# A change to a kernel

A Trainium2 kernel in Tile for eight cores. Each change is traced through the code before it is run; then its result is given, and at the end why.

## The inputs

From the reference program:

~~~python
D_MODEL = 1024
BATCH = 1
SEQ = 128
DEPTH = 2
DEC_BATCH = 1
DEC_SEQ = 512
PAST_LEN = 128
GRID_W = 64
POOL_WINDOWS = (2, 4, 8, 16)
POOL_WIDTH = D_MODEL // 4
POOL_GROUP = POOL_WIDTH // len(POOL_WINDOWS)
HEAD_DIM = 64
N_HEADS = (D_MODEL // 2) // HEAD_DIM
N_KV_HEADS = 2
GQA_GROUP = N_HEADS // N_KV_HEADS
ATTN_WIDTH = N_HEADS * HEAD_DIM
KV_WIDTH = N_KV_HEADS * HEAD_DIM
WINDOW = 128
BLOCK = 128
ROPE_THETA = 10000.0
HY_WIDTH = D_MODEL - POOL_WIDTH - ATTN_WIDTH
HY_ORDER = 2
HY_EMB_DIM = 33
HY_FILTER_HIDDEN = 64
HY_MOD_SHIFT = 0.05
D_FF = 2816
IN_WIDTH = POOL_WIDTH + ATTN_WIDTH + 2 * KV_WIDTH + (HY_ORDER + 1) * HY_WIDTH
N_MOD = 9
NORM_EPS = 1e-6
NEG_INF = -1e30
kernel_name = "hybrid_pool_swa_hyena_diffusion_step"
F32 = jnp.float32
~~~

The reference program's inputs, by name, type and shape, before any split over the cores:

~~~text
x_prompt: bfloat16 [1, 128, 1024]
x_sample: bfloat16 [1, 512, 1024]
cache_k: bfloat16 [1, 2, 128, 2, 64]
cache_v: bfloat16 [1, 2, 128, 2, 64]
c: bfloat16 [1, 1024]
c_ctx: bfloat16 [1024]
ada_w: bfloat16 [2, 1024, 9216]
ada_b: bfloat16 [2, 9216]
norm_w: bfloat16 [2, 3, 1024]
ffn_wg: bfloat16 [2, 2, 1024, 2816]
ffn_wu: bfloat16 [2, 2, 1024, 2816]
ffn_wd: bfloat16 [2, 2, 2816, 1024]
w_in: bfloat16 [2, 1024, 1792]
w_out: bfloat16 [2, 1024, 1024]
pool_w: bfloat16 [2, 4, 64, 64]
pool_scale: bfloat16 [2, 256]
q_norm: bfloat16 [2, 64]
k_norm: bfloat16 [2, 64]
attn_sink: bfloat16 [2, 8]
hy_short_w: bfloat16 [2, 3, 768]
hy_short_b: bfloat16 [2, 768]
hy_f_w1: bfloat16 [2, 33, 64]
hy_f_b1: bfloat16 [2, 64]
hy_f_w2: bfloat16 [2, 64, 64]
hy_f_b2: bfloat16 [2, 64]
hy_f_w3: bfloat16 [2, 64, 1024]
hy_f_b3: bfloat16 [2, 1024]
hy_sin_freq: bfloat16 [2, 2, 64]
hy_decay: bfloat16 [2, 2, 256]
hy_bias: bfloat16 [2, 2, 256]
~~~

## The kernel

This version passes the check below. Parts that the changes do not touch are left out, as marked.

~~~python
import math
import numpy as np
import ml_dtypes
import concourse.bass as bass
import concourse.tile as tile
from concourse import mybir
BF = mybir.dt.bfloat16
HF = mybir.dt.float16
F32 = mybir.dt.float32
I32 = mybir.dt.int32
ALU = mybir.AluOpType
ACT = mybir.ActivationFunctionType
AX = mybir.AxisListType
ALL = ("core_a", "core_b", "hbm")
GROUPS = [list(range(8))]
bf16 = ml_dtypes.bfloat16
EPS = 1e-6
RMAGIC = float(0x5F3759DF)
def input_shard_spec():
    return {
        "c": (None, ALL),
        "c_ctx": (ALL,),
        "ada_w": (None, ALL, None),
        "ffn_wg": (None, None, None, ALL),
        "ffn_wu": (None, None, None, ALL),
        "ffn_wd": (None, None, ALL, None),
    }
def _rsqrt_poly():
    v = np.exp(np.linspace(0, np.log(4.0), 20001)).astype(np.float32)
    i = v.view(np.int32).astype(np.float64)
    y0 = np.rint(i * -0.5 + RMAGIC).astype(np.int32).view(np.float32).astype(np.float64)
    e = v * y0 * y0
    lo, hi = e.min(), e.max()
    k = 400
    x = 0.5 * (lo + hi) + 0.5 * (hi - lo) * np.cos(np.pi * (np.arange(k) + 0.5) / k)
    c2, c1, c0 = np.polyfit(x, x ** -0.5, 2, w=x ** 0.5)
    return float(c0), float(c1), float(c2)
def _tables():
    T = {}
    T["ident"] = np.eye(128).astype(bf16)
    T["ones"] = np.full((128, 128), 1.0 / 1024).astype(bf16)
    T["epsr"] = np.full((1, 256), 1.0).astype(bf16)
# ... lines 43 to 51 left out
    sin = np.zeros((512, 64))
    for h, pos in enumerate((t // 64, t % 64)):
        ang = pos[:, None] * inv[None, :]
        cos[:, h * 32:h * 32 + 16] = np.cos(ang)
# ... lines 56 to 61 left out
    for g, win in enumerate((2, 4, 8, 16)):
        for L in (512, 128):
            P = np.zeros((L, L))
# ... lines 65 to 77 left out
    for L, nm in ((512, "dft"), (128, "dftp")):
        n = 2 * L
        ang = 2 * np.pi * ((np.arange(L)[:, None] * np.arange(L)[None, :]) % n) / n
        C = np.cos(ang)
        S = np.sin(ang)
        S[:, 0] = (-1.0) ** np.arange(L)
        full = np.stack([C, S, S.T]).reshape(3, L // 128, 128, L).transpose(2, 0, 1, 3).reshape(128, -1)
        T[nm] = full.astype(bf16)
    z = []
    tr = []
# ... lines 88 to 102 left out
MANUAL = {mybir.EngineType.PE, mybir.EngineType.DVE, mybir.EngineType.Activation, mybir.EngineType.Pool}
class Stream:
    def __init__(self, name, cond, chunk, idx):
        self.name, self.cond, self.chunk, self.idx = name, cond, chunk, idx
        self.prio = 0
def kernel(tc, ins, outs):
    nc = tc.nc
    V, S, PE, SY, GP = nc.vector, nc.scalar, nc.tensor, nc.sync, nc.gpsimd
    c0, c1, c2 = _rsqrt_poly()
    sc2 = math.sqrt(c2)
    T = {k: nc.inline_tensor(v, name="tab_" + k) for k, v in _tables().items()}
# ... lines 114 to 118 left out
    with ExitStack() as es:
        cst = es.enter_context(tc.sbuf_pool(name="cst", bufs=1))
        wk = es.enter_context(tc.sbuf_pool(name="wk", bufs=2))
        ps = es.enter_context(tc.psum_pool(name="ps", bufs=2))
        def mx(shape, dt=F32, name="mx"):
            return ps.tile(shape, dt, name=name, tag="mx", bufs=4)
        def load(shape, dt, name, src, eng=None, tag=None, bufs=1, pool=None, **kw):
            t_ = (pool or cst).tile(shape, dt, name=name, tag=tag or name, bufs=bufs)
            (eng or SY).dma_start(out=t_[:] if "o" not in kw else kw["o"](t_), in_=src)
            return t_
        flip = [0]
        def evac(out, in_, scale=None, bias=None):
            flip[0] ^= 1
            if flip[0]:
                if scale is None and bias is None:
                    S.copy(out, in_)
                else:
                    S.activation(out, in_, ACT.Identity, scale=1.0 if scale is None else scale, bias=0.0 if bias is None else bias)
            else:
                if scale is None and bias is None:
                    V.tensor_copy(out, in_)
                elif bias is None:
                    V.tensor_scalar(out, in_, scale, None, ALU.mult)
                else:
                    V.tensor_scalar(out, in_, scale, bias, ALU.mult, ALU.add)
        def rsqrt(v_ap, p, n, nm, premul=1.0):
            y = wk.tile([128, n], F32, name="rs_y" + nm)
            a = wk.tile([128, n], F32, name="rs_a" + nm)
            e = wk.tile([128, n], F32, name="rs_e" + nm)
            r = wk.tile([128, n], F32, name="rs_r" + nm)
            V.tensor_scalar(y[:p].bitcast(I32), v_ap.bitcast(I32), -0.5, RMAGIC, ALU.mult, ALU.add)
            V.scalar_tensor_tensor(a[:p], y[:p], sc2, v_ap, ALU.mult, ALU.mult)
            V.tensor_tensor(e[:p], a[:p], y[:p], ALU.mult)
            V.scalar_tensor_tensor(a[:p], e[:p], c1 / sc2, e[:p], ALU.add, ALU.mult)
            V.scalar_tensor_tensor(r[:p], a[:p], c0, y[:p], ALU.add, ALU.mult)
            return r
        def coll(out, in_, stream, rearrange=None, repeat=None):
            with tc.collective(replica_groups=GROUPS, shared_outs=[out], sems=1, stream=stream) as cc:
                (recv,) = cc.sems
                inc = cc.remote_dma_broadcast_einops(out, in_, remote_sem=recv, rearrange=rearrange, repeat=repeat)
                cc.wait_inc(recv, inc, acquire=[out])
        cb = cst.tile([128, 2], BF, name="cb")
        S.dma_start(out=cb[:, 0:1], in_=ins["c_ctx"].rearrange("(p o) -> p o", o=1))
        S.dma_start(out=cb[:, 1:2], in_=ins["c"].rearrange("o p -> p o"))
        ident = load([128, 128], BF, "ident", T["ident"][:, :])
        identh = cst.tile([128, 128], HF, name="identh")
        V.tensor_copy(identh[:], ident[:])
        ada = [cst.tile([128, 9216], BF, name="ada0", tag="ada")]
        SY.dma_start(out=ada[0][:, 0:3072], in_=ins["ada_w"][0, :, 0:3072])
        xs = []
        for j in (0, 1):
            xs.append(load([128, 1024], BF, f"xs{j}", ins["x_sample"][0, 128 * j:128 * j + 128, :], pool=wk, tag=f"rcvS{j}"))
        st1 = cst.tile([128, 128], BF, name="st1")
        st2 = cst.tile([128, 128], BF, name="st2")
        V.memset(st1[:], 0.0)
        V.memset(st2[:], 0.0)
        SY.dma_start(out=st1[0:72, :], in_=ins["ada_b"][0].rearrange("(r f) -> r f", f=128))
        SY.dma_start(out=st1[72:120, :], in_=ins["norm_w"].rearrange("l i (r f) -> (l i r) f", f=128))
        wts = {}
        def load_ffn(l, i):
            g_ = load([128, 8, 352], BF, f"wg{l}{i}", ins["ffn_wg"][l, i].rearrange("(k p) f -> p k f", p=128), tag="wg", bufs=2)
            u_ = load([128, 8, 352], BF, f"wu{l}{i}", ins["ffn_wu"][l, i].rearrange("(k p) f -> p k f", p=128), tag="wu", bufs=2)
            d_ = cst.tile([128, 3, 1024], BF, name=f"wd{l}{i}", tag="wd", bufs=2)
            SY.dma_start(out=d_[:, 0:2, :], in_=ins["ffn_wd"][l, i, 0:256, :].rearrange("(k p) f -> p k f", p=128))
            SY.dma_start(out=d_[0:96, 2, :], in_=ins["ffn_wd"][l, i, 256:352, :])
            wts["f", l, i] = (g_, u_, d_)
        for j in (2, 3):
            xs.append(load([128, 1024], BF, f"xs{j}", ins["x_sample"][0, 128 * j:128 * j + 128, :], pool=wk, tag=f"rcvS{j}"))
        xs.append(load([128, 1024], BF, "xp", ins["x_prompt"][0], pool=wk, tag="rcvP"))
        load_ffn(0, 0)
        xo = wk.tile([80, 1024], BF, name="xo", tag="sndP", bufs=1)
        for j in range(4):
            SY.dma_start(out=xo[16 * j:16 * j + 16, :], in_=ins["x_sample"][0, bass.ds(pid * 16 + 128 * j, 16), :])
        SY.dma_start(out=xo[64:80, :], in_=ins["x_prompt"][0, bass.ds(pid * 16, 16), :])
        SY.dma_start(out=ada[0][:, 3072:9216], in_=ins["ada_w"][0, :, 3072:9216])
        ones = load([128, 128], BF, "ones", T["ones"][:, :])
        def load_win(l):
            wq = cst.tile([128, 8, 192], BF, name=f"wq{l}", tag="wq")
            wb = cst.tile([128, 8, 128], BF, name=f"wb{l}", tag="wb")
            wi = ins["w_in"][l].rearrange("(k p) f -> p k f", p=128)
            SY.dma_start(out=wb[:, :, 0:32], in_=wi[:, :, bass.ds(pid * 32, 32)])
            SY.dma_start(out=wb[:, :, 32:64], in_=wi[:, :, bass.ds(pid * 32 + 1536, 32)])
            SY.dma_start(out=wb[:, :, 64:96], in_=wi[:, :, bass.ds(pid * 32 + 1024, 32)])
            SY.dma_start(out=wb[:, :, 96:128], in_=wi[:, :, bass.ds(pid * 32 + 1280, 32)])
            SY.dma_start(out=wq[:, :, 0:64], in_=wi[:, :, bass.ds(pid * 64 + 256, 64)])
            SY.dma_start(out=wq[:, :, 64:128], in_=wi[:, :, bass.ds(kvh * 64 + 768, 64)])
            SY.dma_start(out=wq[:, :, 128:192], in_=wi[:, :, bass.ds(kvh * 64 + 896, 64)])
            wts["in", l] = (wq, wb)
        load_win(0)
        NR = 12
# ... lines 209 to 222 left out
        SY.dma_start(out=st2[0:72, :], in_=ins["ada_b"][1].rearrange("(r f) -> r f", f=128))
        mask = load([128, 256], BF, "mask", T["mask"][:, :])
        rope = load([128, 512], F32, "rope", T["rope"][:, :])
        zt = load([66, 640], BF, "zt", T["zt"][:, :])
        trow = load([128, 640], F32, "trow", T["trow"][0:1, :].partition_broadcast(128).rearrange("p o f -> p (o f)"))
        pair = load([128, 128], F32, "pair", T["pair"][:, :])
        fw1 = cst.tile([66, 2, 64], BF, name="fw1")
        fw2 = cst.tile([128, 2, 64], BF, name="fw2")
        fw3 = cst.tile([64, 2, 128], BF, name="fw3")
# ... lines 232 to 234 left out
        for l in range(2):
            SY.dma_start(out=fw3[:, l].rearrange("h (d c) -> h d c", d=4), in_=ins["hy_f_w3"][l].rearrange("h (d c) -> h d c", d=4)[:, :, bass.ds(pid * 32, 32)])
        dft = load([128, 3, 4, 512], BF, "dft", T["dft"][:, :].rearrange("p (a b c) -> p a b c", a=3, b=4))
        dftp = load([128, 3, 1, 128], BF, "dftp", T["dftp"][:, :].rearrange("p (a b c) -> p a b c", a=3, b=1))
        band = load([128, 704], BF, "band", T["band"][bass.ds(grp, 1), :, :].rearrange("o p f -> p (o f)"))
        qkn = cst.tile([128, 2, 128], BF, name="qkn")
        sinkb = cst.tile([128, 2], BF, name="sinkb")
        kcr = cst.tile([128, 2, 64], BF, name="kcr")
        vcr = cst.tile([128, 2, 64], BF, name="vcr")
        wo = []
        pw = cst.tile([32, 2, 64], BF, name="pw")
        for l in range(2):
# ... lines 247 to 251 left out
            w_ = cst.tile([128, 1024], BF, name=f"wo{l}")
# ... lines 253 to 257 left out
        epsb = cst.tile([1, 128], BF, name="epsb")
        epsr = cst.tile([1, 16], BF, name="epsr")
        V.memset(epsb[:], 1.0)
        V.memset(epsr[:], EPS)
        scb = cst.tile([128, 2], BF, name="scb")
        S.activation(scb[:], cb[:], ACT.Silu)
        col1 = cst.tile([128, 120], F32, name="col1")
        pt = mx([128, 128], BF, name="ptr")
        PE.transpose(pt[:, 0:120], st1[0:120, :], ident[0:120, 0:120])
        V.tensor_copy(col1[:], pt[:, 0:120])
        modv = {}
        SSt, SHt, GGt = {}, {}, {}
        def mod_stage(l, j0, j1, nm, bias_col):
            n = j1 - j0
            yield 0, 0, {"mx": 1}
            mp = mx([128, n * 16], name="modp")
            for j in range(n * 8):
                PE.matmul(mp[:, 2 * j:2 * j + 2], ada[l][:, (j0 * 8 + j) * 128:(j0 * 8 + j + 1) * 128], scb[:], start=True, stop=True)
            ms = cst.tile([128, n * 16], F32, name="ms" + nm)
            yield 0.03 * n * 8, 0
            V.tensor_copy(ms[:], mp[:])
            em.rel()
            mr = wk.tile([128, 8, n * 16], F32, name="mr" + nm, tag="mr", bufs=1)
            coll(mr[:], ms[:], "mod", repeat="R p f -> S p R f")
            yield 0, 4.5
            m1 = cst.tile([128, n * 16], F32, name="m1" + nm)
            V.tensor_reduce(m1[:], mr[:].rearrange("p r f -> p f r"), AX.X, ALU.add)
            mm = cst.tile([128, n, 8, 2], F32, name="mm" + nm)
            V.tensor_tensor(mm[:], m1[:].rearrange("p (a b c) -> p a b c", a=n, b=8),
                            bias_col.rearrange("p (a b) -> p a b", a=n).unsqueeze(3).to_broadcast([128, n, 8, 2]), ALU.add)
            for j in range(j0, j1):
                i, kind = divmod(j, 3)
                src = mm[:, j - j0]
                if kind == 0:
                    SHt[l, i] = src
                elif kind == 1:
                    t_ = cst.tile([128, 8, 2], F32, name=f"ss{l}{i}")
                    V.scalar_tensor_tensor(t_[:], src, 1.0, col1[:, 72 + (l * 3 + i) * 8:72 + (l * 3 + i) * 8 + 8].unsqueeze(2).to_broadcast([128, 8, 2]), ALU.add, ALU.mult)
                    SSt[l, i] = t_
                else:
                    if i != 1:
                        t_ = cst.tile([128, 8, 2], F32, name=f"gg{l}{i}")
                        V.tensor_scalar(t_[:], src, 0.5, None, ALU.mult)
                        GGt[l, i] = t_
                    else:
                        GGt[l, i] = src
                    em.set(("mod", l, i), 0.5)
        class Emitter:
            def __init__(self):
                self.tasks = []
                self.ev = {}
                self.t = 0.0
                self.live = 0
                self.held = {}
            def add(self, gen, prio, need=()):
                self.tasks.append([prio, len(self.tasks), 0.0, tuple(need), gen, 0, None])
            def rel(self, n=1):
                self.live -= n
            def set(self, name, delay=0.0):
                self.ev[name] = self.t + delay
            def run(self):
                while self.tasks:
# ... lines 320 to 339 left out
                    except StopIteration:
                        self.tasks.remove(k)
                        continue
                    cost, delay, o = r if len(r) == 3 else (r[0], r[1], {})
                    self.t += cost
                    k[2] = self.t + delay
                    k[3] = tuple(o.get("need", ()))
                    k[5] = o.get("mx", 0)
                    k[6] = o.get("lock")
                    if "unlock" in o:
                        del self.held[o["unlock"]]
                    if "prio" in o:
                        k[0] = o["prio"]
                    for e in o.get("set", ()):
                        self.ev[e] = k[2]
        em = Emitter()
        def start_stream(s):
            xt = s.xt
            ss = wk.tile([128, 1], F32, name="ss0")
            v = wk.tile([128, 1], F32, name="v0")
            junk = wk.tile([128, 1024], BF, name="junk", tag="hc", bufs=1)
            if s.idx % 2 == 0:
                S.activation(junk[:], xt[:], ACT.Square, accum_out=ss[:])
            else:
                V.scalar_tensor_tensor(junk[:], xt[:], 1.0, xt[:], ALU.mult, ALU.mult, accum_out=ss[:])
            V.tensor_scalar(v[:], ss[:], 1.0 / 1024, EPS, ALU.mult, ALU.add)
            r = rsqrt(v[:], 128, 1, "s")
            xn = wk.tile([128, 1024], BF, name="xn", tag="snd" + s.name, bufs=1)
            V.tensor_scalar(xn[:], xt[:], r[:], None, ALU.mult)
            yield 0, 2.5, {"need": [] if s.idx < 2 else [("mod", 0, 0)], "mx": 0 if s.idx < 2 else 1}
            h = wk.tile([128, 8, 128], HF, name="h" + s.name, bufs=1)
            p_ = ps.tile([128, 8, 128], BF, name="xtp", tag="dn" if s.idx < 2 else "mx", bufs=2 if s.idx < 2 else 4)
            for d in range(8):
                PE.transpose(p_[:, d, :], xn[:, 128 * d:128 * d + 128], ident[:])
            yield 0.6, 0.1, {"need": [("mod", 0, 0)]}
            for d in range(8):
                if d % 2:
                    S.activation(h[:, d, :], p_[:, d, :], ACT.Identity, scale=SSt[0, 0][:, d, s.cond:s.cond + 1], bias=SHt[0, 0][:, d, s.cond:s.cond + 1])
                else:
                    V.tensor_scalar(h[:, d, :], p_[:, d, :], SSt[0, 0][:, d, s.cond:s.cond + 1], SHt[0, 0][:, d, s.cond:s.cond + 1], ALU.mult, ALU.add)
            s.h = lambda d: h[:, d, :]
            if s.idx >= 2:
                em.rel()
            yield 0, 1.0
        def send(s, snd, banks, g):
            for e in range(4):
                S.activation(snd[:, :, e, :], banks[0][:, e, :].rearrange("p (r j) -> p r j", r=8), ACT.Identity, scale=g[:, e, s.cond:s.cond + 1], bias=0.0)
            V.tensor_tensor(snd[:, :, 4:8, :].rearrange("p r d j -> p d r j"), banks[1][:].rearrange("p d (r j) -> p d r j", r=8),
                            g[:, 4:8, s.cond:s.cond + 1].unsqueeze(3).to_broadcast([128, 4, 8, 16]), ALU.mult)
        def ffn(s, l, i):
            wg_, wu_, wd_ = wts["f", l, i // 2]
            hm = wk.tile([128, 3, 128], BF, name="hm")
            sg = wk.tile([128, 3, 128], BF, name="sg")
            for b, w_ in enumerate((wg_, wu_)):
                yield 0, 0, {"lock": "gu"[b]}
                acc = ps.tile([128, 3, 128], F32, name="gu"[b], bufs=1)
# ... lines 396 to 404 left out
                else:
                    V.tensor_tensor(hm[:, 0:2, :], sg[:, 0:2, :], acc[:, 0:2, :], ALU.mult)
                    V.tensor_tensor(hm[0:96, 2, :], sg[0:96, 2, :], acc[0:96, 2, :], ALU.mult)
                yield 0.45, 0.05 if b == 0 else 0.75, {"unlock": "gu"[b], "prio": s.prio - (3, 7)[b], "need": [] if b == 0 else [("mod", l, i)]}
            banks = [ps.tile([128, 4, 128], F32, name="dn", bufs=2) for _ in range(2)]
            for b in range(2):
                for f in range(3):
                    m = 128 if f < 2 else 96
                    for e in range(4):
                        d = 4 * b + e
                        PE.matmul(banks[b][:, e, :], wd_[0:m, f, 128 * d:128 * d + 128], hm[0:m, f, :], start=(f == 0 and e == 0), stop=(f == 2), skip_group_check=True)
            s.snd = wk.tile([128, 8, 8, 16], BF, name="snd" + s.name, bufs=1)
            send(s, s.snd, banks, GGt[l, i])
            em.set(("ffn", s.name, l, i))
            yield 1.35, 0
        def exchange(s, l, i):
            base = s.prio
            rcv = wk.tile([128, 8, 128], BF, name="rcv" + s.name, bufs=1)
            coll(rcv[:], s.snd[:].rearrange("p s d j -> p s (d j)"), "x" + s.name, rearrange="R p S f -> S p R f")
            l2, i2 = (l, i + 1) if i < 2 else (l + 1, 0)
            yield 0, 0.9 + 4.0, {"prio": base - 50}
            t1 = wk.tile([128, 4, 128], BF, name="t1")
            V.tensor_tensor(t1[:], rcv[:, 0:4, :], rcv[:, 4:8, :], ALU.add)
            t2 = wk.tile([128, 2, 128], BF, name="t2")
            V.tensor_tensor(t2[:], t1[:, 0:2, :], t1[:, 2:4, :], ALU.add)
            t3 = wk.tile([128, 128], F32, name="t3")
            V.tensor_tensor(t3[:], t2[:, 0, :], t2[:, 1, :], ALU.add)
            xn = wk.tile([128, 8, 16], F32, name="x" + s.name)
            V.tensor_tensor(xn[:].rearrange("p d j -> p (d j)"), s.x[:].rearrange("p d j -> p (d j)"), t3[:], ALU.add)
            s.x = xn
            if l2 == 2:
                yield 0, 1.6
                return
            sq = wk.tile([128, 8, 16], BF, name="sq")
            S.activation(sq[:], xn[:], ACT.Square)
            yield 0, 2.0, {"need": [("mod", l2, i2)], "mx": 1}
            vps = mx([128, 16], name="vps")
            PE.matmul(vps[:], epsb[:], epsr[:, 0:16], start=True, stop=False)
            for d in range(8):
                PE.matmul(vps[:], ones[:], sq[:, d, :], start=False, stop=(d == 7))
            xm = wk.tile([128, 8, 16], F32, name="xm")
            cd = s.cond
            V.tensor_tensor(xm[:], xn[:], SSt[l2, i2][:, :, cd:cd + 1].to_broadcast([128, 8, 16]), ALU.mult)
            yield 0.25, 0.1
            r = rsqrt(vps[:], 128, 16, "x")
            em.rel()
            xr = wk.tile([128, 8, 16], F32, name="xr")
            V.tensor_tensor(xr[:], xm[:], r[:].unsqueeze(1).to_broadcast([128, 8, 16]), ALU.mult)
            ho = wk.tile([128, 8, 16], HF, name="ho" + s.name, bufs=1)
            V.tensor_tensor(ho[:], xr[:], SHt[l2, i2][:, :, cd:cd + 1].to_broadcast([128, 8, 16]), ALU.add)
            yield 0, 0.6
            hr = wk.tile([128, 8, 8, 16], HF, name="h" + s.name, bufs=1)
            coll(hr[:].rearrange("p r d j -> p r (d j)"), ho[:].rearrange("p d j -> p (d j)"), "x" + s.name, repeat="R p f -> S p R f")
            s.h = lambda d: hr[:, :, d, :]
            s.hr = hr
            yield 0, 1.2 + 4.0, {"prio": base}
        RNG = ((0, 512), (512, 128))
        MAGIC = 12582912.0
        cols = cst.tile([128, 96], F32, name="cols")
        sinkf = cst.tile([128, 2], F32, name="sinkf")
        sink8 = cst.tile([128, 2], F32, name="sink8")
        kcT = cst.tile([64, 2, 128], BF, name="kcT")
        coef = {}
        ropew = {}
        def col(l, r, p0=0, p1=128):
            return cols[p0:p1, 72 + NR * l + r:72 + NR * l + r + 1]
        def prep0():
            yield 0, 0, {"mx": 1}
            pt2 = mx([128, 128], BF, name="ptr2")
            PE.transpose(pt2[:, 0:96], st2[0:96, :], ident[0:96, 0:96])
            V.tensor_copy(cols[:], pt2[:, 0:96])
            V.tensor_copy(sinkf[:], sinkb[:])
            V.tensor_scalar(sink8[:], sinkf[:], 8.0, None, ALU.mult)
            em.rel()
            yield 0.2, 1.0, {"set": ["prep0"]}
        def prep(l):
            cn = wk.tile([128, 4, 2, 64], F32, name="cn", bufs=1)
            sn = wk.tile([128, 4, 2, 64], F32, name="sn", bufs=1)
            w_ = qkn[:, l, :].rearrange("p (t d) -> p t d", t=2)
            for t_ in range(2):
                V.tensor_tensor(cn[:, :, t_, :], rope[:, 0:256].rearrange("p (a d) -> p a d", a=4), w_[:, t_, :].unsqueeze(1).to_broadcast([128, 4, 64]), ALU.mult)
                for h in range(2):
                    for x_ in range(2):
                        o = 32 * h + 16 * x_
                        o2 = 32 * h + 16 * (1 - x_)
                        V.tensor_tensor(sn[:, :, t_, o:o + 16], rope[:, 256:512].rearrange("p (a d) -> p a d", a=4)[:, :, o:o + 16], w_[:, t_, o2:o2 + 16].unsqueeze(1).to_broadcast([128, 4, 16]), ALU.mult)
            ropew[l] = (cn, sn)
            wpl = cst.tile([64, 1024], BF, name=f"wpl{l}", tag="wpl")
            SY.dma_start(out=wpl[:], in_=ins["w_out"][l, bass.ds(grp * 64, 64), :])
            yield 0, 0, {"mx": 2}
            pk = mx([128, 256], BF, name="pk")
            PE.transpose(pk[0:64, 0:128], kcr[:, l, :], ident[:])
            V.tensor_copy(kcT[:, l, :], pk[0:64, 0:128])
            pp_ = mx([128, 64], BF, name="ppw")
            PE.transpose(pp_[0:64, 0:32], pw[:, l, :], ident[0:32, 0:32])
            pwT = wk.tile([64, 32], BF, name="pwT")
            V.tensor_scalar(pwT[:], pp_[0:64, 0:32], col(l, 11, 0, 64), None, ALU.mult)
            em.rel(2)
            yield 0.2, 2.5, {"mx": 2}
            for h in range(2):
                pf = mx([128, 512], name="pf")
                PE.matmul(pf[0:32, :], pwT[:], wpl[:, 512 * h:512 * h + 512], start=True, stop=True)
                evac(wo[l][0:32, 512 * h:512 * h + 512], pf[0:32, :])
            em.rel(2)
            yield 0.6, 0.6, {"set": [("prep", l)]}
        def filters(l):
            nd = wk.tile([128, 1], F32, name="nd")
            V.scalar_tensor_tensor(nd[:], col(l, 1), -1.0, col(l, 1), ALU.mult, ALU.min)
            dk = wk.tile([128, 640], F32, name="dk", bufs=1)
            S.activation(dk[:], trow[:], ACT.Exp, scale=nd[:])
            V.tensor_scalar(dk[:], dk[:], 0.05, None, ALU.add)
            fr = wk.tile([64, 2], F32, name="fr")
            fb = wk.tile([64, 2], F32, name="fb")
            V.tensor_scalar(fr[:], cols[0:64, 72 + NR * l + 5:72 + NR * l + 7], 1.0 / (2 * math.pi), None, ALU.mult)
            V.tensor_tensor(fb[:], fr[:], cols[0:64, 72 + NR * l + 3:72 + NR * l + 5], ALU.mult)
            def sine(p_, q, w, out):
                t_ = wk.tile([64, 512], F32, name="fa", bufs=1)
                V.tensor_scalar(t_[:, 0:w], p_, fr[:, q:q + 1], fb[:, q:q + 1], ALU.mult, ALU.add)
                r_ = wk.tile([64, 512], F32, name="fr_", bufs=1)
                V.tensor_scalar(r_[:, 0:w], t_[:, 0:w], MAGIC, MAGIC, ALU.add, ALU.subtract)
                V.tensor_tensor(t_[:, 0:w], t_[:, 0:w], r_[:, 0:w], ALU.subtract)
                S.activation(out, t_[:, 0:w], ACT.Sin, scale=6.283185)
            kf = wk.tile([128, 640], F32, name="kf", bufs=1)
            asum = wk.tile([128, 2], F32, name="asum")
            for q, (o, w) in enumerate(RNG):
# ... lines 530 to 532 left out
                h1 = wk.tile([64, 512], F32, name="fh1", tag="fr_", bufs=1)
                yield 0.25, 0.1
                sine(p1[0:64, 0:w], 0, w, h1[:, 0:w])
                em.rel()
                hl = wk.tile([128, 512], BF, name="fhl", bufs=1)
                yield 0, 2.0
# ... lines 539 to 544 left out
                h2 = wk.tile([64, 512], BF, name="fh2", bufs=1)
                sine(p2[0:64, 0:w], 1, w, h2[:, 0:w])
                em.rel()
                yield 0, 2.8, {"mx": 1}
                p3 = mx([128, 512], name="fp3")
# ... lines 550 to 553 left out
                V.tensor_reduce(asum[:, q:q + 1], kf[:, o:o + w], AX.X, ALU.add, apply_absolute_value=True)
                em.rel()
                yield 0, 1.2
            yield 0, 0, {"mx": 1}
            pa = mx([128, 2], name="pa")
            PE.matmul(pa[:], pair[:], asum[:], start=True, stop=True)
            rk = wk.tile([128, 2], F32, name="rk")
            yield 0.1, 0.2
            V.tensor_scalar(rk[:], pa[:], 1e-6, None, ALU.add)
            em.rel()
            V.reciprocal(rk[:], rk[:])
            kn = wk.tile([128, 640], BF, name="kn", bufs=1)
            for q, (o, w) in enumerate(RNG):
                V.tensor_scalar(kn[:, o:o + w], kf[:, o:o + w], rk[:, q:q + 1], None, ALU.mult)
                V.tensor_tensor(kn[0:64, o:o + 1], kn[0:64, o:o + 1], col(l, 2, 0, 64), ALU.add)
            yield 0, 1.6, {"mx": 1}
            pT = mx([128, 5, 128], BF, name="pkT")
            for a in range(5):
                PE.transpose(pT[:, a, :], kn[:, 128 * a:128 * a + 128], ident[:])
            kT_ = wk.tile([128, 5, 128], BF, name="kT_", bufs=1)
            yield 0.4, 0.1
            S.copy(kT_[:], pT[:])
            em.rel()
            sm = wk.tile([128, 5, 64], BF, name="fsm", bufs=1)
            df = wk.tile([128, 5, 64], BF, name="fdf", bufs=1)
# ... lines 579 to 582 left out
            for q, (nt, tb, base) in enumerate(((4, dft, 0), (1, dftp, 4))):
# ... lines 584 to 598 left out
                k1 = cst.tile([128, 2, 2 * nt, 32], F32, name=f"k1{l}{q}")
                k2 = cst.tile([128, 2, 2 * nt, 32], F32, name=f"k2{l}{q}")
# ... lines 601 to 611 left out
        def mixer_in(s, l):
# ... lines 613 to 619 left out
            hc = wk.tile([128, 8, 128], HF, name="hc", bufs=1)
# ... lines 621 to 630 left out
            ss = wk.tile([128, 2], F32, name="qss")
            for t_ in range(2):
                jk = wk.tile([128, 64], F32, name="qjk")
                S.activation(jk[:], pq[:, t_, :], ACT.Square, accum_out=ss[:, t_:t_ + 1])
            S.copy(st["v"][:, c, :], pq[:, 2, :])
            rs = wk.tile([128, 2, 64], F32, name="rsn")
            if s.cond == 0:
                V.tensor_tensor(rs[:], pq[:, 0:2, :], qkn[:, l, :].rearrange("p (t d) -> p t d", t=2), ALU.mult)
            else:
                cn, sn = ropew[l]
                rc = wk.tile([128, 2, 64], F32, name="rc")
                r2 = wk.tile([128, 2, 64], F32, name="r2")
# ... lines 643 to 649 left out
            vv = wk.tile([128, 2], F32, name="qvv")
            V.tensor_scalar(vv[:], ss[:], 1.0 / 64, EPS, ALU.mult, ALU.add)
            r = rsqrt(vv[:], 128, 2, "q")
            qb = wk.tile([128, 2, 64], HF, name="qb")
            V.tensor_tensor(qb[:], rs[:], r[:].unsqueeze(2).to_broadcast([128, 2, 64]), ALU.mult)
            if s.cond == 0:
                V.tensor_copy(st["kv"][:, 0:64], qb[:, 1, :])
                V.tensor_copy(st["kv"][:, 64:128], st["v"][:, 0, :])
                kvr = wk.tile([128, 8, 128], BF, name="kvr", bufs=1)
# ... lines 659 to 672 left out
        def attn_block(l, st, cond, j, nblk):
# ... lines 674 to 676 left out
            W = nl + (128 if ctx else 0)
# ... lines 678 to 687 left out
            m = wk.tile([128, 1], F32, name="am")
            V.reduce_max(m[:], sp[:, 0:W], axis=AX.X)
            nb = wk.tile([128, 1], F32, name="anb")
            V.tensor_scalar(nb[:], m[:], sink8[:, l:l + 1], -0.125, ALU.max, ALU.mult)
            pr = wk.tile([128, 512], BF, name="pr")
            sm = wk.tile([128, 1], F32, name="asm")
            S.activation(pr[:, 0:W], sp[:, 0:W], ACT.Exp, bias=nb[:], scale=0.125, accum_out=sm[:])
            es_ = wk.tile([128, 1], F32, name="aes")
# ... lines 696 to 698 left out
            dn = wk.tile([128, 1], F32, name="adn")
            V.tensor_tensor(dn[:], sm[:], es_[:], ALU.add)
            V.reciprocal(dn[:], dn[:])
            pn = wk.tile([128, 512], BF, name="pn_")
            V.tensor_scalar(pn[:, 0:W], pr[:, 0:W], dn[:], None, ALU.mult)
            yield 0, 0.9, {"mx": 1}
            nb_ = W // 128
            pT = mx([128, 4, 128], BF, name="ppT")
            for a in range(nb_):
                PE.transpose(pT[:, a, :], pn[:, 128 * a:128 * a + 128], ident[:])
            yield 0.08 * nb_, 0
            pTs = wk.tile([128, 4, 128], BF, name="pTs")
            evac(pTs[:, 0:nb_, :], pT[:, 0:nb_, :])
            em.rel()
            yield 0, 0.6, {"mx": 1}
            op = mx([128, 128], name="op")
# ... lines 715 to 718 left out
            evac(st["YT"][64:128, 128 * j:128 * j + 128], op[64:128, :])
            em.rel()
            em.set(("att", l, cond, j), 0.5)
        def conv_step(l, st, cond, nt, c):
            lo = max(0, 128 * c - 1)
            hi = 128 * c + 127 if c < nt - 1 else 128 * nt
            up, uc = st["up"], st["uc"]
            ua = wk.tile([128, 130], F32, name="ua")
            w = hi - lo
            V.tensor_scalar(ua[:, 0:w], up[:, 1 + lo:1 + hi], col(l, 8), col(l, 10), ALU.mult, ALU.add)
            V.scalar_tensor_tensor(ua[:, 0:w], up[:, lo:hi], col(l, 7), ua[:, 0:w], ALU.mult, ALU.add)
            V.scalar_tensor_tensor(uc[:, lo:hi], up[:, 2 + lo:2 + hi], col(l, 9), ua[:, 0:w], ALU.mult, ALU.add)
        def hyena(l, st, cond, nt):
            q = 0 if nt == 4 else 1
            L = 128 * nt
            tb = dft if q == 0 else dftp
            uc = st["uc"]
            ut = wk.tile([128, nt, 128], BF, name=f"ut{nt}", bufs=1)
            for c in range(nt + 1):
                if c < nt:
                    yield 0, 0, {"need": [("up", l, cond, c)]}
                    conv_step(l, st, cond, nt, c)
                    yield 0, 1.3
                if c > 0:
                    yield 0, 0, {"mx": 1}
                    pT = mx([128, 128], BF, name="puT")
                    PE.transpose(pT[:], uc[:, 128 * c - 128:128 * c], ident[:])
                    S.copy(ut[:, c - 1, :], pT[:])
                    em.rel()
                    yield 0.08, 0.4
            yield 0, 0, {"need": [("coef", l)]}
            k1, k2 = coef[l, q]
            z = ut[:, :, 64:96]
            for o in range(2):
# ... lines 753 to 759 left out
                o1 = wk.tile([128, 2 * nt, 32], F32, name=f"o1{nt}", tag="o1", bufs=1)
                o2 = wk.tile([128, 2 * nt, 32], F32, name=f"o2{nt}", tag="o2", bufs=1)
                V.tensor_tensor(o1[:], zp[:], k1[:, o], ALU.mult)
                V.tensor_tensor(o2[:], zp[:], k2[:, o], ALU.mult)
                Y = wk.tile([128, 2 * nt, 32], BF, name=f"yf{nt}", tag="yf")
                V.tensor_tensor(Y[:, 0:nt, :], o1[:, 0:nt, :], o2[:, nt:2 * nt, :], ALU.subtract)
                V.tensor_tensor(Y[:, nt:, :], o2[:, 0:nt, :], o1[:, nt:2 * nt, :], ALU.add)
                em.rel()
                if o == 0:
                    yield 0, 0, {"mx": 1}
# ... lines 770 to 777 left out
                    S.copy(st["YT"][0:32, :], dp[0:32, 0:L])
                    em.rel()
                yield 0.07 * nt if o == 0 else 0, 0.3 + 0.25 * nt
                if o == 0:
# ... lines 782 to 788 left out
                    z1 = wk.tile([128, nt, 32], BF, name=f"z1{nt}")
                    V.tensor_tensor(z1[:], yp[:], ut[:, :, 96:128], ALU.mult)
                    z = z1
                    em.rel()
                    yield 0, 0.4
                else:
                    for a in range(nt):
# ... lines 796 to 800 left out
                        V.tensor_tensor(st["YT"][32:64, 128 * a:128 * a + 128], yp[32:64, :], uc[32:64, 128 * a:128 * a + 128], ALU.mult)
                        em.rel()
                        em.set(("hy", l, cond, a), 0.5)
        def out_proj(s, l):
            st = s.state(l)
            c = s.chunk
            yield 0, 0, {"need": [("hy", l, s.cond, c), ("att", l, s.cond, c), ("prep", l), ("mod", l, 1)], "prio": s.prio - 30}
            banks = [ps.tile([128, 4, 128], F32, name="dn", bufs=2) for _ in range(2)]
            for d in range(8):
                PE.matmul(banks[d // 4][:, d % 4, :], wo[l][:, 128 * d:128 * d + 128], st["YT"][:, 128 * c:128 * c + 128], start=True, stop=True)
            s.snd = wk.tile([128, 8, 8, 16], BF, name="snd" + s.name, bufs=1)
            send(s, s.snd, banks, GGt[l, 1])
            yield 0.5, 0
        states = {}
        def state(cond, l):
            if (cond, l) not in states:
                nt, nm = (4, "S") if cond else (1, "P")
                st = {
                    "qT": wk.tile([64, nt, 128], HF, name="qT" + nm, bufs=1),
                    "kT": wk.tile([64, nt, 128], HF, name="kT" + nm, bufs=1),
                    "v": wk.tile([128, nt, 64], BF, name="v" + nm, bufs=1),
                    "up": wk.tile([128, 128 * nt + 2], BF, name="up" + nm, bufs=1),
                    "uc": wk.tile([128, 128 * nt], BF, name="uc" + nm, bufs=1),
                    "YT": wk.tile([128, 128 * nt], BF, name="YT" + nm, bufs=1),
                }
                if not cond:
                    st["kv"] = wk.tile([128, 128], BF, name="kv" + nm, bufs=1)
                V.memset(st["up"][:, 0:1], 0.0)
                V.memset(st["up"][:, 128 * nt + 1:128 * nt + 2], 0.0)
                states[cond, l] = st
            return states[cond, l]
        def final(s):
            xb = wk.tile([128, 8, 16], BF, name="xb")
# ... lines 834 to 836 left out
            for d in range(8):
                PE.transpose(pf[0:16, d, :], xb[:, d, :], ident[:])
            xf = wk.tile([16, 1024], BF, name="xf", bufs=1)
            em.rel()
            S.copy(xf[:, 0:512], pf[0:16, 0:4].rearrange("p d j -> p (d j)"))
            V.tensor_copy(xf[:, 512:1024], pf[0:16, 4:8].rearrange("p d j -> p (d j)"))
            fr_ = cst.tile([16, 8, 1024], BF, name="fr" + s.name, tag="ada")
# ... lines 844 to 846 left out
            yield 0.4, 0
        def run_stream(s):
            yield from start_stream(s)
            for l in range(2):
                for i in (0, 1, 2):
                    s.prio = (100 * (3 * l + i) + 10 * s.idx) + (1000 if s.cond == 0 else 0)
                    yield 0, 0, {"prio": s.prio, "need": [("w", l, i)]}
                    if i == 1:
                        yield 0, 0, {"prio": s.prio - 40}
                        yield from mixer_in(s, l)
                        yield from out_proj(s, l)
                    else:
                        yield from ffn(s, l, i)
                    yield from exchange(s, l, i)
            yield from final(s)
        def loads():
            everyone = [s.name for s in streams]
            em.set(("w", 0, 0))
            em.set(("w", 0, 1))
            em.set(("w", 0, 2))
            yield 0, 0, {"need": [("ffn", n, 0, 0) for n in everyone]}
            load_ffn(1, 0)
            em.set(("w", 1, 0))
            yield 0, 0, {"need": [("win", n, 0) for n in everyone]}
            load_win(1)
            em.set(("w", 1, 1))
            yield 0, 0, {"need": [("ffn", n, 0, 2) for n in everyone]}
            load_ffn(1, 1)
            em.set(("w", 1, 2))
        def mods():
            yield from mod_stage(0, 0, 3, "a", col1[:, 0:24])
            yield from mod_stage(0, 3, 9, "b", col1[:, 24:72])
            ada.append(cst.tile([128, 9216], BF, name="ada1", tag="ada"))
            for q in range(3):
                SY.dma_start(out=ada[1][:, 3072 * q:3072 * q + 3072], in_=ins["ada_w"][1, :, 3072 * q:3072 * q + 3072])
            yield 0, 15, {"prio": 2000, "need": [("ffn", "P", 0, 0), "prep0"]}
            yield from mod_stage(1, 0, 9, "c", cols[:, 0:72])
        streams = [Stream(f"S{c}", 1, c, c) for c in range(4)] + [Stream("P", 0, 0, 4)]
        for s in streams:
            s.xt = xs[s.idx]
            s.state = lambda l, cond=s.cond: state(cond, l)
        po = mx([128, 8, 80], BF, name="po")
        for d in range(8):
            PE.transpose(po[:, d, :], xo[:, 128 * d:128 * d + 128], ident[0:80, 0:80])
        for s in streams:
            s.x = wk.tile([128, 8, 16], F32, name="x" + s.name)
            V.tensor_copy(s.x[:], po[:, :, 16 * s.idx:16 * s.idx + 16])
        em.add(mods(), -1000)
        em.add(loads(), -2000)
        em.set("small", 30)
        em.add(prep0(), 5, need=["small"])
        for s in streams:
            em.add(run_stream(s), -500 + s.idx)
        for l in range(2):
            em.add(filters(l), 40 if l == 0 else 3000, need=["prep0"] if l == 0 else [("coef", 0)])
            em.add(prep(l), 45 if l == 0 else 3001, need=["prep0"] if l == 0 else [("qk", 0, 1, 3)])
            for cond, nt in ((1, 4), (0, 1)):
                base = 100 * (3 * l + 1) + (1000 if cond == 0 else 0)
                em.add((lambda l=l, cond=cond, nt=nt: (yield from hyena(l, state(cond, l), cond, nt)))(), base - 45, need=[("up", l, cond, 0)])
                for j in range(nt):
                    em.add((lambda l=l, cond=cond, nt=nt, j=j: (yield from attn_block(l, state(cond, l), cond, j, nt)))(), base - 42 + j,
                           need=[("qk", l, cond, a) for a in range(max(0, j - 1), min(nt, j + 2))] + ["prep0", ("prep", l)])
        with tc.manual_schedule(engines=MANUAL):
            em.run()
~~~

## The check

Each version is built for the chip and then run in the instruction-level simulator with its race detector on. The run must end, and the outputs must be finite and agree with the reference within bounds. A version can fail by a data race, a semaphore race, a deadlock, NaN or inf, wrong values, a read of memory that it has not written, or a refusal by the build. The simulator fills memory that was never written with NaN and refuses most reads of bytes that still belong to an earlier tile. Tile gives a tile its slot at its first write; tiles of one tag take their slots in the order in which the code first writes them, while other ready work may be reordered; a deadlock over slots is found when the kernel is built.

## Change 1, to the kernel above

~~~diff
--- before.py
+++ after.py
@@ -164,7 +164,10 @@
         identh = cst.tile([128, 128], HF, name="identh")
         V.tensor_copy(identh[:], ident[:])
         ada = [cst.tile([128, 9216], BF, name="ada0", tag="ada")]
-        SY.dma_start(out=ada[0][:, 0:3072], in_=ins["ada_w"][0, :, 0:3072])
+        def load_ada(l, q0, q1):
+            for q in range(q0, q1):
+                SY.dma_start(out=ada[l][:, 1024 * q:1024 * q + 1024], in_=ins["ada_w"][l, :, 1024 * q:1024 * q + 1024])
+        load_ada(0, 0, 3)
         xs = []
         for j in (0, 1):
             xs.append(load([128, 1024], BF, f"xs{j}", ins["x_sample"][0, 128 * j:128 * j + 128, :], pool=wk, tag=f"rcvS{j}"))
@@ -176,11 +179,16 @@
         SY.dma_start(out=st1[72:120, :], in_=ins["norm_w"].rearrange("l i (r f) -> (l i r) f", f=128))
         wts = {}
         def load_ffn(l, i):
-            g_ = load([128, 8, 352], BF, f"wg{l}{i}", ins["ffn_wg"][l, i].rearrange("(k p) f -> p k f", p=128), tag="wg", bufs=2)
-            u_ = load([128, 8, 352], BF, f"wu{l}{i}", ins["ffn_wu"][l, i].rearrange("(k p) f -> p k f", p=128), tag="wu", bufs=2)
+            g_ = cst.tile([128, 8, 352], BF, name=f"wg{l}{i}", tag="wg", bufs=2)
+            u_ = cst.tile([128, 8, 352], BF, name=f"wu{l}{i}", tag="wu", bufs=2)
             d_ = cst.tile([128, 3, 1024], BF, name=f"wd{l}{i}", tag="wd", bufs=2)
-            SY.dma_start(out=d_[:, 0:2, :], in_=ins["ffn_wd"][l, i, 0:256, :].rearrange("(k p) f -> p k f", p=128))
-            SY.dma_start(out=d_[0:96, 2, :], in_=ins["ffn_wd"][l, i, 256:352, :])
+            for t_, nm in ((g_, "ffn_wg"), (u_, "ffn_wu")):
+                for k in range(0, 8, 2):
+                    SY.dma_start(out=t_[:, k:k + 2, :], in_=ins[nm][l, i].rearrange("(k p) f -> p k f", p=128)[:, k:k + 2, :])
+            for f in range(3):
+                m = 128 if f < 2 else 96
+                for h in range(2):
+                    SY.dma_start(out=d_[0:m, f, 512 * h:512 * h + 512], in_=ins["ffn_wd"][l, i, 128 * f:128 * f + m, 512 * h:512 * h + 512])
             wts["f", l, i] = (g_, u_, d_)
         for j in (2, 3):
             xs.append(load([128, 1024], BF, f"xs{j}", ins["x_sample"][0, 128 * j:128 * j + 128, :], pool=wk, tag=f"rcvS{j}"))
@@ -190,7 +198,7 @@
         for j in range(4):
             SY.dma_start(out=xo[16 * j:16 * j + 16, :], in_=ins["x_sample"][0, bass.ds(pid * 16 + 128 * j, 16), :])
         SY.dma_start(out=xo[64:80, :], in_=ins["x_prompt"][0, bass.ds(pid * 16, 16), :])
-        SY.dma_start(out=ada[0][:, 3072:9216], in_=ins["ada_w"][0, :, 3072:9216])
+        load_ada(0, 3, 9)
         ones = load([128, 128], BF, "ones", T["ones"][:, :])
         def load_win(l):
             wq = cst.tile([128, 8, 192], BF, name=f"wq{l}", tag="wq")
@@ -366,20 +374,20 @@
             r = rsqrt(v[:], 128, 1, "s")
             xn = wk.tile([128, 1024], BF, name="xn", tag="snd" + s.name, bufs=1)
             V.tensor_scalar(xn[:], xt[:], r[:], None, ALU.mult)
-            yield 0, 2.5, {"need": [] if s.idx < 2 else [("mod", 0, 0)], "mx": 0 if s.idx < 2 else 1}
+            yield 0, 2.5, {"need": [] if s.idx < 1 else [("mod", 0, 0)], "mx": 0 if s.idx < 1 else 2}
             h = wk.tile([128, 8, 128], HF, name="h" + s.name, bufs=1)
-            p_ = ps.tile([128, 8, 128], BF, name="xtp", tag="dn" if s.idx < 2 else "mx", bufs=2 if s.idx < 2 else 4)
+            pp = [ps.tile([128, 4, 128], BF, name="xtp", tag="dn" if s.idx < 1 else "mx", bufs=2 if s.idx < 1 else 4) for _ in range(2)]
             for d in range(8):
-                PE.transpose(p_[:, d, :], xn[:, 128 * d:128 * d + 128], ident[:])
+                PE.transpose(pp[d // 4][:, d % 4, :], xn[:, 128 * d:128 * d + 128], ident[:])
             yield 0.6, 0.1, {"need": [("mod", 0, 0)]}
             for d in range(8):
-                if d % 2:
-                    S.activation(h[:, d, :], p_[:, d, :], ACT.Identity, scale=SSt[0, 0][:, d, s.cond:s.cond + 1], bias=SHt[0, 0][:, d, s.cond:s.cond + 1])
+                if d < 4:
+                    S.activation(h[:, d, :], pp[0][:, d, :], ACT.Identity, scale=SSt[0, 0][:, d, s.cond:s.cond + 1], bias=SHt[0, 0][:, d, s.cond:s.cond + 1])
                 else:
-                    V.tensor_scalar(h[:, d, :], p_[:, d, :], SSt[0, 0][:, d, s.cond:s.cond + 1], SHt[0, 0][:, d, s.cond:s.cond + 1], ALU.mult, ALU.add)
+                    V.tensor_scalar(h[:, d, :], pp[1][:, d - 4, :], SSt[0, 0][:, d, s.cond:s.cond + 1], SHt[0, 0][:, d, s.cond:s.cond + 1], ALU.mult, ALU.add)
             s.h = lambda d: h[:, d, :]
-            if s.idx >= 2:
-                em.rel()
+            if s.idx >= 1:
+                em.rel(2)
             yield 0, 1.0
         def send(s, snd, banks, g):
             for e in range(4):
@@ -419,6 +427,7 @@
             yield 1.35, 0
         def exchange(s, l, i):
             base = s.prio
+            yield 0, 0, {"need": ["own"]}
             rcv = wk.tile([128, 8, 128], BF, name="rcv" + s.name, bufs=1)
             coll(rcv[:], s.snd[:].rearrange("p s d j -> p s (d j)"), "x" + s.name, rearrange="R p S f -> S p R f")
             l2, i2 = (l, i + 1) if i < 2 else (l + 1, 0)
@@ -877,26 +886,32 @@
             yield from mod_stage(0, 0, 3, "a", col1[:, 0:24])
             yield from mod_stage(0, 3, 9, "b", col1[:, 24:72])
             ada.append(cst.tile([128, 9216], BF, name="ada1", tag="ada"))
-            for q in range(3):
-                SY.dma_start(out=ada[1][:, 3072 * q:3072 * q + 3072], in_=ins["ada_w"][1, :, 3072 * q:3072 * q + 3072])
+            load_ada(1, 0, 9)
             yield 0, 15, {"prio": 2000, "need": [("ffn", "P", 0, 0), "prep0"]}
             yield from mod_stage(1, 0, 9, "c", cols[:, 0:72])
         streams = [Stream(f"S{c}", 1, c, c) for c in range(4)] + [Stream("P", 0, 0, 4)]
         for s in streams:
             s.xt = xs[s.idx]
             s.state = lambda l, cond=s.cond: state(cond, l)
-        po = mx([128, 8, 80], BF, name="po")
-        for d in range(8):
-            PE.transpose(po[:, d, :], xo[:, 128 * d:128 * d + 128], ident[0:80, 0:80])
-        for s in streams:
-            s.x = wk.tile([128, 8, 16], F32, name="x" + s.name)
-            V.tensor_copy(s.x[:], po[:, :, 16 * s.idx:16 * s.idx + 16])
-        em.add(mods(), -1000)
+        def own_columns():
+            yield 0, 0, {"mx": 1}
+            po = mx([128, 8, 80], BF, name="po")
+            for d in range(8):
+                PE.transpose(po[:, d, :], xo[:, 128 * d:128 * d + 128], ident[0:80, 0:80])
+            for s in streams:
+                s.x = wk.tile([128, 8, 16], F32, name="x" + s.name)
+                V.tensor_copy(s.x[:], po[:, :, 16 * s.idx:16 * s.idx + 16])
+            em.rel()
+            em.set("own")
+        em.set("x0", 7)
+        em.set("late", 17)
+        em.add(own_columns(), -300, need=["late"])
+        em.add(mods(), -1000, need=["x0"])
         em.add(loads(), -2000)
-        em.set("small", 30)
+        em.set("small", 34)
         em.add(prep0(), 5, need=["small"])
         for s in streams:
-            em.add(run_stream(s), -500 + s.idx)
+            em.add(run_stream(s), -500 + s.idx, need=["x0"])
         for l in range(2):
             em.add(filters(l), 40 if l == 0 else 3000, need=["prep0"] if l == 0 else [("coef", 0)])
             em.add(prep(l), 45 if l == 0 else 3001, need=["prep0"] if l == 0 else [("qk", 0, 1, 3)])
~~~

### Trace

1. The diff in order.
- `load_ada` replaces the `ada[0]` loads with 1024-column DMAs (q = 0..2, later 3..8).
- `load_ffn` makes `g_`, `u_`, `d_` directly and fills them in pieces. Tags `wg`, `wu`, `wd` are as before.
- `start_stream`: two `[128, 4, 128]` BF PSUM tiles per stream. S0 takes both `dn` slots, and S1, S2, S3 and P take two `mx` slots each. The Scalar/Vector split is by half instead of by parity. `em.rel(2)`.
- `exchange`: one added yield with need `own`.
- `mods`: nine DMAs for `ada[1]`.
- The block making `po` and every `s.x`, formerly ahead of all emitter tasks, becomes the task `own_columns`, priority -300, need `late` (17). `x0` (7) gates `mods` and the streams. `small` goes from 30 to 34.

2. `load_ada`. `1024 * q` for q = 0, 1, 2 covers 0..3071. q = 3 starts at 3072, and q = 8 covers 8192..9215. The union is all 9216 columns. For l = 1, `ada.append(...)` stands before `load_ada(1, 0, 9)`, so `ada[l]` exists. Closed.

3. `load_ffn`. k = 0, 2, 4, 6 writes slices 0:2 to 6:8, all eight. For `d_`, f = 0 and f = 1 take 128 rows each, and f = 2 takes `ffn_wd` rows 256..351 into `d_[0:96, 2, ...]`. h = 0, 1 covers 1024 columns. The DRAM and SBUF shapes match: `[128, 2, 352]`, `[128, 512]`, `[96, 512]`. The FFN reads only `wd_[0:m, f, ...]` with m = 96 at f = 2, so the unwritten rows 96..127 stay unread. Closed.

4. PSUM in `start_stream`. A half is 4 x 128 x 2 = 1024 bytes, padded to one 2 KiB bank. The slots are `mx` 4, `dn` 2, `g` 1, `u` 1, making 8 banks, as before. `pp[d // 4][:, d % 4, :]` runs (0,0), (0,3) at d = 3, (1,0) at d = 4, (1,3) at d = 7. The readers use `pp[0][:, d, :]` for d < 4 and `pp[1][:, d - 4, :]` after. Scalar and Vector now read different banks. The Trainium skill's PSUM page says that two engines on one bank and quadrant at once raise a collision, and this split keeps the two readers on different banks. `"mx": 2` pairs with `em.rel(2)` for idx >= 1. Closed for indices and counts.

5. `s.x` and `own`. `exchange` reads `s.x[:]` only after its new yield, and `own_columns` assigns `s.x` for all five streams before `em.set("own")`. `base = s.prio` is unaffected. `po` is 8 x 80 x 2 = 1280 bytes, one bank, with `"mx": 1` and one `em.rel()`. The names are defined when read. Closed.

6. What else did the old place of `po` protect? It reads `xo`, declared `xo = wk.tile([80, 1024], BF, name="xo", tag="sndP", bufs=1)`. In `start_stream` stands `xn = wk.tile([128, 1024], BF, name="xn", tag="snd" + s.name, bufs=1)`. For stream P, `s.name` is "P", so the tag is `sndP`, in the same pool `wk`, with one slot. The slot of `xo` must be released before P's `xn` gets its first write, and the release depends on every accessor of `xo`, including the eight transposes into `po`.
Before the change those transposes were emitted ahead of every emitter task, hence ahead of P's `xn`. The order now has to be worked out.

7. Emission order. The body of `run` is partly left out, but its printed part keeps a time `self.t`, a ready time `k[2]`, and needs. Lower priority numbers are the urgent ones (`loads` at -2000, `"prio": base - 50` to hasten).
- t = 7: `x0` admits `mods` (-1000) and the streams (-500 to -496).
- Mod stage "a" emits 24 matmuls, costing 0.03 x 24 = 0.72, then its copy to `ms` and the collective, ready again near 12.2.
- Streams S0, S1, S2, S3, P emit their first segments near t = 7 to 8, each at cost 0. P's segment ends with `V.tensor_scalar(xn[:], xt[:], r[:], None, ALU.mult)`, the first write of the second `sndP` tile.
- `own_columns` waits for `late` at 17. Even if all needs were met together, P at -496 goes ahead of own at -300.
So P's `xn` write is placed on Vector ahead of the `po` transposes on PE.

8. Could this merely delay Vector until PE reaches the transposes? PE and DVE are both in `MANUAL`, so each keeps the emitted order. Vector holds at P's `xn` until PE has done the `po` transposes. The question is whether any PE instruction before `po` needs a Vector instruction behind that `xn`.
- Near 12.2 `mods` emits `V.tensor_reduce(m1...)`, `mm`, `SSt`, `GGt`. All sit behind P's `xn`. The event `("mod", 0, 0)` comes near 12.7.
- Stage "b" emits 48 matmuls (1.44), then `V.tensor_copy(ms[:], mp[:])` near 13.6, again behind.
- S0's third segment writes `h[:, 4..7, :]` on Vector from `SSt[0, 0]`. It too is behind, and even Scalar's half reads `SSt`, which Vector makes.
- About 1.0 later S0 enters `ffn`, with `("w", 0, 0)` set at the start by `loads`. Its gate matmuls, which take the stream's h, are due near 15, before 17. The exact matmul lines are left out, but the `mx` tag gives a second dependence.

9. The `mx` dependence from printed lines alone. The `mx` tiles in first-write order start `ptr`, stage-a `modp`, stage-b `modp`, then S1's two halves and further stream halves. The second half of S1 is already the fifth tile over four slots. S1's second half is read by `V.tensor_scalar` into `h` and stage-b `modp` by `V.tensor_copy`, both behind P's `xn`. `po`, coming after them in the tag, can get a slot only as earlier tiles are released by such Vector reads, once S2's halves have followed. S1, S2 and S3 (-499 to -497) also outrank own (-300).

10. The cycle: P's `xn` write on Vector waits for `xo`'s slot. The slot waits for the `po` transposes. They stand on PE behind matmuls that need `h`, and need an `mx` slot, and both wait for Vector instructions behind P's `xn`. Nothing outside can break it: the `sndP` tag has one slot, and the DMAs that fill `xo` do not release it. Tile's slot allocation finds this at build time.

11. Does `own` add a second hazard? `exchange` needs `own`, while P's later `snd` tile also uses `sndP`, after P's `xn`. That order would be fine on its own. The other tags `sndS0`..`sndS3` have no `xo` in them. `small` only moves `prep0`. No further fault.

12. Weighing: the DMA splits, PSUM halves, counts and names close. The moved read of `xo` does not: its one-slot tag is claimed by P's `xn` before the read is emitted, and two engines held in program order then wait on each other. The remaining doubt is the hidden part of `run`, but by both time and priority P's segment precedes own. The forecast is a deadlock over slots, found while building.

Verdict before the run: it deadlocks (chance of passing: 4 in 100).

### Result

The version deadlocked.

~~~text
concourse.bass_interp.DeadlockException: Deadlock detected!
Tile xn_395 (needed by I-396, InstTensorScalarPtr from kernel.py::376) is waiting for a slot of tag 'sndP' of pool 'wk' (bufs=1); all of that tag's slots are held by xo_149.
Tile mrb_467 (needed by I-468, InstRemoteDMABroadcastHostgenTriggerAnt from kernel.py::156) is waiting for a slot of tag 'mr' of pool 'wk' (bufs=1); all of that tag's slots are held by mra_311.
Tile xtp_493 (needed by I-498, InstMatmult from kernel.py::381) is waiting for a slot of tag 'mx' of pool 'ps' (bufs=4); all of that tag's slots are held by modp_416, xtp_481, xtp_482, xtp_492.
Tile wg10_1204 (needed by I-1207, InstDMACopy from kernel.py::187) is waiting for a slot of tag 'wg' of pool 'cst' (bufs=2); all of that tag's slots are held by wg00_132, wg01_251.
Tile wu10_1205 (needed by I-1211, InstDMACopy from kernel.py::187) is waiting for a slot of tag 'wu' of pool 'cst' (bufs=2); all of that tag's slots are held by wu00_133, wu01_252.
Tile wd10_1206 (needed by I-1215, InstDMACopy from kernel.py::191) is waiting for a slot of tag 'wd' of pool 'cst' (bufs=2); all of that tag's slots are held by wd00_134, wd01_253.
Tile wb1_1800 (needed by I-1801, InstDMACopy from kernel.py::207) is waiting for a slot of tag 'wb' of pool 'cst' (bufs=1); all of that tag's slots are held by wb0_164.
If the tiles on a line above must be live at the same time, raise bufs= for their tag or give some of them another tag.
Core 0, ins I-409, InstTensorReduce from kernel.py::292 deadlocked waiting for instruction I-396, InstTensorScalarPtr from kernel.py::376 to start in instruction I-409
Core 0, ins I-411, InstTensorTensor from kernel.py::294 deadlocked waiting for instruction I-409, InstTensorReduce from kernel.py::292 to complete in instruction I-411
Core 0, ins I-413, InstTensorScalarPtr from kernel.py::303 deadlocked waiting for instruction I-411, InstTensorTensor from kernel.py::294 to complete in instruction I-413
[cut]
~~~

## Trying a fix

Steps 6 to 10 found it: `xn_395` (I-396) waits for `sndP`, held by `xo_149`, and I-409 waits behind I-396, so `mra_311` and `modp_416` stay held. Moving `po` set it off. `xo` needs a slot not claimed before `own_columns`: `xf` is first written in `final`. The message is cut.

~~~diff
--- before.py
+++ after.py
@@ -195,5 +195,5 @@
         xs.append(load([128, 1024], BF, "xp", ins["x_prompt"][0], pool=wk, tag="rcvP"))
         load_ffn(0, 0)
-        xo = wk.tile([80, 1024], BF, name="xo", tag="sndP", bufs=1)
+        xo = wk.tile([80, 1024], BF, name="xo", tag="xf", bufs=1)
         for j in range(4):
             SY.dma_start(out=xo[16 * j:16 * j + 16, :], in_=ins["x_sample"][0, bass.ds(pid * 16 + 128 * j, 16), :])
~~~

With `xo` out of `sndP`, P's `xn` needs no transposes of `po`, so Vector can pass it and free `mr` and `mx`. `xf` already has one slot of 2048 bytes per partition, the size of `xo`, so space should not grow. `final` follows exchanges that need `own`, so every `xf` comes after the reads of `xo`. The risk is a second fault hidden so far, in the PSUM order or the left-out part of `run`; a pass is likely. Chance of passing: 85 in 100.

The patched version passed the check.

The run confirms that freeing `sndP` of `xo` ends the deadlock and that no second fault stops the check; the patched version was not run on a chip. The patch cures the fault. It keeps the late `own_columns` and every other line of the change, and gives up no overlap: the `xf` tiles already follow the reads of `xo` through `own`. The code shows no second place to mend, since `sndS0` to `sndS3` hold no `xo`.

## Why change 1 failed

The rule that decides the case is that a one-slot tag passes to its next tile only after the readers of the earlier tile, while the engines in `MANUAL` keep the emitted order. It comes from the code and the message. Before the change, the `po` transposes were emitted ahead of `em.run()`, so the last read of `xo` always preceded P's `xn` and the tag was safe.

On a chip. The build stops while the instructions are being ordered, so no program exists and nothing reaches a chip.

The trace in hindsight. The forecast of a deadlock over slots was right. Step 6 decided it, and steps 7, 9 and 10 carried it to the cycle.

Step 7 rested on the left-out choice inside `run`; the message settles it, since the reduction of mod stage "a" waits for P's `xn` write. Step 8's gate matmuls near 15 rested on left-out `ffn` lines. The message bears out the `mx` path of step 9 instead. Step 11 named no second fault, and the patched version met none in the check.

To carry over. When a tile's last read moves into a later scheduled task, find every other tile of its one-slot tag. Check in the emitted engine order that no later tile's first write now precedes that read, either on the read's own engine or on an engine whose later work the read depends on.
